# A change to a kernel

A Trainium2 kernel in Tile. Each change is traced through the code before it is run; then its result is given, and at the end why.

## The inputs

From the reference program:

~~~python
D_MODEL = 1024
BATCH = 1
SEQ = 1024
DEPTH = 1
PLE_DIM = 256
CONV_WIDTH = 512
CONV_GROUPS = 8
CONV_K = 3
N_HEADS = 8
N_KV_HEADS = 2
HEAD_DIM = 64
GROUP_SIZE = N_HEADS // N_KV_HEADS
ATTN_WIDTH = N_HEADS * HEAD_DIM
KV_WIDTH = N_KV_HEADS * HEAD_DIM
MIX_WIDTH = CONV_WIDTH + ATTN_WIDTH
N_BRANCH = 3
IN_COLS = 3 * CONV_WIDTH + ATTN_WIDTH + 2 * N_BRANCH * KV_WIDTH + N_BRANCH * N_HEADS
CMP_LEN = 32
CMP_STRIDE = 16
SEL_BLOCK = 64
N_SEL = 8
WINDOW = 512
Q_BLOCK = 128
D_FF = 2816
FFN_K = 3
ROPE_THETA = 10000.0
EPS = 1e-6
NEG = -1e30
SEL_FORCE = 1e4
kernel_name = 'hybrid_shortconv_nsa_convffn_ple'
_first_inputs = setup_inputs
_narrow_inputs = setup_inputs
~~~

The reference program's inputs, by name, type and shape:

~~~text
x: float32 [1, 1024, 1024]
p: float32 [1, 1, 1024, 256]
g_mix: float32 [1, 1024]
w_in: float32 [1, 1024, 2840]
w_conv_mix: float32 [1, 3, 512]
cmp_pe_k: float32 [1, 32, 64]
cmp_w1_k: float32 [1, 2048, 64]
cmp_w2_k: float32 [1, 64, 64]
cmp_pe_v: float32 [1, 32, 64]
cmp_w1_v: float32 [1, 2048, 64]
cmp_w2_v: float32 [1, 64, 64]
g_gn_conv: float32 [1, 512]
g_gn_attn: float32 [1, 512]
w_out: float32 [1, 1024, 1024]
g_ffn: float32 [1, 1024]
w_up: float32 [1, 1024, 5632]
w_ffn_conv: float32 [1, 3, 5632]
w_down: float32 [1, 2816, 1024]
g_ple: float32 [1, 1024]
w_ple_gate: float32 [1, 1024, 1024]
w_ple_proj: float32 [1, 256, 1024]
g_final: float32 [1024]
~~~

## The kernel

This version passes the check below. Parts that the changes do not touch are left out, as marked.

~~~python
import math
from contextlib import ExitStack
import numpy as np
import concourse.bass as bass
import concourse.tile as tile
from concourse import mybir
from concourse._compat import with_exitstack
F32 = mybir.dt.float32
F32R = mybir.dt.float32r
I32 = mybir.dt.int32
AF = mybir.ActivationFunctionType
ALU = mybir.AluOpType
AX = mybir.AxisListType
P = 128
S = 1024
D = 1024
KC = D // P
CW = 512
NH = 8
HD = 64
NG = 2
DFF = 2816
NF = DFF // P
NI = S // P
NEG = -1e30
EPS = 1e-6
SCALE = HD ** -0.5
GS = 2
V_MIX, V_FFN, V_PLE, V_FIN, V_GNC, V_GNA, V_CONV, V_FCONV = 0, 8, 16, 24, 32, 36, 40, 52
NV = 52 + 3 * 2 * NF
@with_exitstack
def hybrid_layer(ctx: ExitStack, tc: tile.TileContext, xT, pT, w_in, w_vg, w_out, w_up, w_down,
                 w_pg, w_pt, w_pp, g_fin, c_w1, c_pe, c_w2, vecs, rope, rope_c, wmask, cmask, cones, topk, eye, out, out2):
    nc = tc.nc
    load = nc.sync.dma_start
    const = ctx.enter_context(tc.tile_pool(name="const", bufs=1))
    small = ctx.enter_context(tc.tile_pool(name="small", bufs=2))
    pages = ctx.enter_context(tc.tile_pool(name="pages", bufs=1))
    psum = ctx.enter_context(tc.tile_pool(name="psum", bufs=1, space=bass.MemoryType.PSUM))
    dram = ctx.enter_context(tc.tile_pool(name="dram", bufs=1, space=bass.MemoryType.DRAM))
    mix, wstack = ExitStack(), ExitStack()
    mixp = mix.enter_context(tc.tile_pool(name="mix", bufs=1, side="right"))
    wpools = [wstack.enter_context(tc.tile_pool(name="weights", bufs=1))]
    def page(shape, name, dt=F32):
        return pages.tile(shape, dt, tag="pg", name=name, bufs=NPAGE)
    def wpage(shape, name, dt=F32):
        return wpools[-1].tile(shape, dt, tag="wt", name=name, bufs=NWT)
    def bank(name):
        return psum.tile([P, 512], F32, tag="pb", name=name, bufs=NPB)
    def sbank(name):
        return psum.tile([P, 512], F32, tag="sb", name=name, bufs=8 - NPB)
    def pair(name):
        return [sbank(f"{name}_0"), bank(f"{name}_1")]
    def f32(ap):
        return ap.bitcast(F32)
    def hs(hf):
        return slice(hf * 512, hf * 512 + 512)
    vec = const.tile([P, NV], F32, name="vec")
    load(vec, vecs)
    ident = const.tile([P, P], F32, name="ident")
    same = const.tile([P, P], F32, name="same")
    ones = const.tile([P, 2], F32, name="ones")
    nc.vector.memset(ones, 1.0)
    zero = const.tile([P, 1], F32, name="zero")
    nc.vector.memset(zero, 0.0)
    eps = const.tile([P, 1], F32, name="eps")
    nc.vector.memset(eps, EPS)
    warm = const.tile([P, 1], F32, name="warm")
    nc.scalar.activation(warm, zero, AF.Copy)
    def col(k):
        return vec[:, k:k + 1]
    lo_of = ["dve"]
    def split(x, hi, lo, hi_eng="act", lo_eng=None):
        if hi_eng == "act":
            nc.scalar.activation(hi, x, AF.Copy)
        else:
            nc.vector.tensor_copy(hi, x)
        (nc.gpsimd if (lo_eng or lo_of[0]) == "pool" else nc.vector).tensor_sub(lo, x, f32(hi))
    def split_gain(x, g, hi, lo):
        nc.scalar.activation(hi, x, AF.Copy, scale=g)
        nc.vector.scalar_tensor_tensor(lo, x, g, f32(hi), op0=ALU.mult, op1=ALU.subtract)
    opool = []
    order, src_of, raw_of, parts_of, got, sent = [], {}, {}, {}, [0], [0]
    hold = {"out00", "up0"}
    with_raw = {}
    def plan(key, src, n):
        order.append(key)
        src_of[key] = (src, n)
    def fetch(upto):
        while got[0] < min(upto, len(order)) and order[got[0]] not in hold:
            key = order[got[0]]
            got[0] += 1
            src, n = src_of[key]
            if key.startswith("out"):
                raw = opool[0].tile([P, n], F32, tag="or", name=f"{key}_r", bufs=2)
            else:
                raw = wpools[-1].tile([P, n], F32, tag="wr", name=f"{key}_r", bufs=NWR)
            load(raw, src)
            raw_of[key] = raw
    def send(upto):
        fetch(upto)
        while sent[0] < min(upto, got[0]):
            key = order[sent[0]]
            sent[0] += 1
            n = src_of[key][1]
            raw = raw_of.pop(key)
            if key.startswith("out"):
                hi, lo = (opool[0].tile([P, n], F32R, tag="ot", name=f"{key}_{u}", bufs=4) for u in "hl")
            else:
                hi = wpage([P, n], f"{key}_h", F32R)
                lo = wpage([P, n], f"{key}_l", F32R)
            split(raw, hi, lo, lo_eng="pool" if key.startswith("up") else None)
            parts_of[key] = (hi, lo)
            if key in with_raw:
                with_raw[key](raw)
    def weights(key, width=P, ahead=None):
        send(order.index(key) + 1 + (AHEAD if ahead is None else ahead))
        hi, lo = parts_of.pop(key)
        n = src_of[key][1] // width
        return [[t[:, k * width:(k + 1) * width] for k in range(n)] for t in (hi, lo)]
    def mm3(ps, wh, wl, mh, ml, start, stop):
        nc.tensor.matmul(ps, wh, mh, start=start, stop=False)
        nc.tensor.matmul(ps, wh, ml, start=False, stop=False)
        nc.tensor.matmul(ps, wl, mh, start=False, stop=stop)
    def proj(w, mov, ps_of, halves=(0, 1)):
        wh, wl = w
        mh, ml = mov
        n = len(wh)
        for hf in halves:
            for k in range(n):
                mm3(ps_of(hf), wh[k], wl[k], mh[k][:, hs(hf)], ml[k][:, hs(hf)], k == 0, k == n - 1)
    def both(ps):
        return lambda hf: ps[hf]
    def each(fn, out_, ps, *more):
        for hf in range(2):
            fn(out_[:, hs(hf)], ps[hf], *[m[:, hs(hf)] for m in more])
    def sumsq(acc, x, first, name, eng=None):
        if first:
            nc.scalar.activation(acc, x, AF.Square)
        else:
            sq = page([P, x.shape[-1]], name + "sq")
            nc.scalar.activation(sq, x, AF.Square)
            (eng or nc.vector).tensor_add(acc, acc, sq)
    def rsqrt(ms, n, name, eng=None):
        v = eng or nc.vector
        f = ms.shape[-1]
        if name not in NEWTON:
            rs = small.tile([P, 32], F32, tag="rr", name=name + "rr", bufs=1)[:, 0:f]
# ... lines 149 to 151 left out
        bits = small.tile([P, 32], I32, tag="nb", name=name + "nb", bufs=1)[:, 0:f]
        x, y = (small.tile([P, 32], F32, tag="n" + u, name=name + "n" + u, bufs=1)[:, 0:f] for u in "xy")
# ... lines 154 to 157 left out
        for _ in range(3):
# ... lines 159 to 162 left out
    def rstd_steps(res, accs, n, name, room=page, also=None):
        t = accs[0].shape[-1]
        f = t // 32
        reds = []
        for q, acc in enumerate(accs):
            tr = page([P, t], f"{name}tr{q}")
            nc.vector.transpose(tr, acc)
            red = page([P, f], name + "red1") if q else small.tile([P, 32], F32, tag="red", name=name + "red", bufs=1)
            nc.vector.tensor_reduce(red[:, 0:f], tr.rearrange("p (f b) -> p f b", b=32), axis=AX.X, op=ALU.add)
            reds.append(red)
        yield
        ps = bank(name + "s")
        for q, red in enumerate(reds):
            nc.tensor.matmul(ps[:, 0:f], same, red[:, 0:f], start=q == 0, stop=q == len(reds) - 1)
        rs = rsqrt(ps[:, 0:f], n, name)
        rb = room([P, t], name + "rb")
        nc.vector.transpose(rb, rs.unsqueeze(2).to_broadcast([P, f, 32]))
        res.append(rb)
        if also:
            also(rs)
        yield
    def rstd_rows(accs, n, name, also=None):
        res = []
        for _ in rstd_steps(res, accs, n, name, page, also):
            pass
        return res[0]
    def plan_in(t):
        plan(f"in{t}", w_in[t], KC * P)
    for t in (0, 1, 2, 3, 4, 5):
        plan_in(t)
# ... lines 193 to 196 left out
    for a in range(0, KC, 3):
        n = min(3, KC - a) * 280
        plan(f"vg{a}", w_vg[:, a * 280:a * 280 + n], n)
    for j in range(4):
        for t in (16 + j, 8 + j, 12 + j):
            plan_in(t)
    for part in range(2):
        for c in range(KC):
            plan(f"out{part}{c}", w_out[c][:, part * 512:part * 512 + 512], 512)
    groups = [list(range(a, min(a + GS, NF))) for a in range(0, NF, GS)]
    for n in range(len(groups) + 1):
        if n < len(groups):
            for j in groups[n]:
                plan(f"up{2 * j}", w_up[2 * j], KC * P)
                plan(f"up{2 * j + 1}", w_up[2 * j + 1], KC * P)
        if n:
            for j in groups[n - 1]:
                plan(f"down{j}", w_down[j], D)
    for c in range(KC):
        plan(f"pg{c}", w_pg[c], KC * P)
    for q in range(2):
        for kk in range(4):
            plan(f"pt{q}{kk}", w_pt[q, kk], KC * P)
    xh, xl = [], []
    xacc = page([P, S], "xacc")
    pa = pair("ka")
    pb = pair("kb")
    xts = [page([P, S], f"xt{k}") for k in range(KC)]
    first = []
    for t in range(2):
        raw = wpools[-1].tile([P, KC * P], F32, tag="wr", name=f"in{t}_r", bufs=NWR)
# ... lines 228 to 231 left out
    def first_load(t, u):
        load(first[t][0][:, cut[u]], w_in[t][:, cut[u]])
    def first_split(t, u):
        split(*[v[:, cut[u]] for v in first[t]], hi_eng=("dve", "act")[u])
# ... lines 236 to 271 left out
        for (wh, wl), ps in ((wa, pa), (wb, pb)):
            for hf in range(2):
                mm3(ps[hf], wh[k], wl[k], xh[k][:, hs(hf)], xl[k][:, hs(hf)], k == 0, k == KC - 1)
    rstd = const.tile([P, NI], F32, name="rstd")
    def columns(rs):
        for g in range(4):
            sl = slice(32 * g, 32 * g + 32)
            nc.scalar.activation(rstd[sl], rs[sl, g::4], AF.Copy)
    rb = rstd_rows([xacc], D, "x", columns)
    nc.vector.tensor_mul(cosr, cosr, rb)
    nc.gpsimd.tensor_mul(sinr, sinr, rb)
    def rope_pair(pa, pb, name):
        o1, o2, m1, m2 = (page([P, S], name + q) for q in ("o1", "o2", "m1", "m2"))
        each(nc.vector.tensor_mul, o1, pa, cosr)
        each(nc.vector.tensor_mul, o2, pa, sinr)
        each(nc.vector.tensor_mul, m1, pb, sinr)
        each(nc.vector.tensor_mul, m2, pb, cosr)
        nc.vector.tensor_sub(o1, o1, m1)
        nc.vector.tensor_add(o2, o2, m2)
        h1, l1, h2, l2 = (page([P, S], name + q, F32R) for q in ("h1", "l1", "h2", "l2"))
        split(o1, h1, l1, lo_eng="pool")
        split(o2, h2, l2, lo_eng="pool")
        return [h1, h2, l1, l2]
    ks = [page([P, S], f"ks{g}", F32R) for g in range(NG)]
    kw = [mixp.tile([P, NI, 192], F32R, name=f"kw{g}") for g in range(NG)]
# ... lines 297 to 302 left out
    LP = S + 16
    cmp_stack = ExitStack()
    cmpp = cmp_stack.enter_context(tc.tile_pool(name="cmpp", bufs=1, side="right"))
    ckb = cmpp.tile([P, 2, 64], F32, name="ckb")
    load(ckb, rope_c)
    vc = mixp.tile([P, NG, HD], F32, name="vc")
    nc.vector.memset(vc, 0.0)
    def cmp_proj(kind):
        n = "kv"[kind] + "cmp"
        pk = pair(n)
        proj(weights(f"in{2 + kind}"), xm, both(pk))
        kv = page([P, S], n + "kv")
        each(nc.vector.tensor_mul, kv, pk, rb)
        kh = page([P, S], n + "kh", F32R)
        kl = page([P, S], n + "kl", F32R)
        split(kv, kh, kl)
        return kh, kl
    def pe_part(kind):
        n = "kv"[kind] + "cmp"
        pe = cmpp.tile([P, 16], F32, name=n + "pe")
        load(pe, c_pe[kind])
        w1s[kind] = cmpp.tile([P, HD], F32, name=n + "w1s")
        def run(raw):
            w1p = page([P, 16, HD], n + "w1p")
            nc.vector.tensor_mul(w1p, raw.rearrange("p (q d) -> p q d", d=HD), pe.unsqueeze(2).to_broadcast([P, 16, HD]))
            nc.vector.tensor_reduce(w1s[kind], w1p.rearrange("p q d -> p d q"), axis=AX.X, op=ALU.add)
        with_raw[f"c1{kind}"] = run
# ... lines 330 to 332 left out
    def stack(kind, kh, kl):
        n = "kv"[kind] + "cmp"
        st = []
        for q, o in enumerate((kh, kl)):
            s = cmpp.tile([P, NG, LP], F32R, tag="kst", name=f"{n}st{q}", bufs=2)
            nc.vector.tensor_copy(s[:, :, S - 1:], zero.unsqueeze(2).to_broadcast([P, NG, LP - S + 1]))
            for g in range(NG):
                load(f32(s)[0:64, g, 0:S], f32(o)[64 * g:64 * g + 64, :])
                load(f32(s)[64:128, g, 0:S - 1], f32(o)[64 * g:64 * g + 64, 1:])
            st.append(s)
        return st
    def compress(kind, st):
# ... lines 345 to 353 left out
        bias = cmpp.tile([64, 1], F32, tag="b", name=n + "b")
        nc.vector.tensor_copy(bias, pbias[0:64, 0:1])
        hid = cmpp.tile([64, P], F32, tag="hid", name=n + "hid")
        nc.scalar.activation(hid, ph[0:64, 0:P], AF.Silu, bias=bias)
        hh = cmpp.tile([64, P], F32R, tag="hh", name=n + "hh")
        hl = cmpp.tile([64, P], F32R, tag="hl", name=n + "hl")
        split(hid, hh, hl, lo_eng="dve")
        w2 = cmpp.tile([64, 2 * P], F32, tag="w2", name=n + "w2")
        load(w2, c_w2[kind])
        w2h = cmpp.tile([64, 2 * P], F32R, tag="w2h", name=n + "w2h")
        w2l = cmpp.tile([64, 2 * P], F32R, tag="w2l", name=n + "w2l")
        split(w2, w2h, w2l, lo_eng="dve")
        po = bank(n + "o")
        if kind == 0:
# ... lines 368 to 370 left out
            ta = cmpp.tile([P, NG, 64], F32, name="kca")
# ... lines 372 to 377 left out
            kch = cmpp.tile([P, NG, 64], F32R, name="kch")
            kcl = cmpp.tile([P, NG, 64], F32R, name="kcl")
# ... lines 380 to 389 left out
    qd = dram.tile([P, NG, 4, S], F32, name="qd")
    def queries(g, between=None):
        ps = []
        for q in range(2):
            t = pair(f"q{g}{q}")
            proj(weights(f"in{4 + 2 * g + q}"), xm, both(t))
            ps.append(t)
            if between and q == 0:
                between()
        parts = rope_pair(ps[0], ps[1], f"q{g}")
        send(sent[0] + 2)
        for q, o in enumerate(parts):
            load(qd[32 * q:32 * q + 32, g].rearrange("r a t -> a r t"), f32(o))
# ... lines 403 to 409 left out
    halves = mix.enter_context(tc.tile_pool(name="halves", bufs=1, side="right"))
    def half(shape, name, dt=F32):
        return halves.tile(shape, dt, tag="hp", name=name, bufs=NHALF)
    vsw = [page([P, 4, 256], f"vsw{k}") for k in range(2)]
    gates = mixp.tile([P, NI, NH, 3], F32, name="gates")
    wvh, wvl = [], []
    for a in range(0, KC, 3):
        wh, wl = weights(f"vg{a}", width=280)
# ... lines 418 to 420 left out
        sl = slice(i * P, (i + 1) * P)
# ... lines 422 to 429 left out
    def q_load(i):
        b = Block()
        b.i = i
        b.tok = slice(i * P, (i + 1) * P)
# ... lines 434 to 439 left out
        b.stat = mixp.tile([P, 11, NH], F32, bufs=2, tag="stat", name=f"stat{i}")
# ... lines 441 to 443 left out
    wm = mixp.tile([P, 640], F32, name="wm")
    load(wm, wmask)
    cm = mixp.tile([P, NI, 64], F32, name="cm")
    load(cm, cmask)
    c01 = mixp.tile([P, 64], F32, name="c01")
    load(c01, cones)
    tk = mixp.tile([P, 2, 4, 16], F32, name="tk")
    load(tk, topk)
    def bc(ap, n):
        return ap.unsqueeze(2).to_broadcast([P, ap.shape[1], n])
    def evac(out_, in_):
        return nc.scalar.activation(out_, in_, AF.Copy)
    def score(b, ps, h, segs):
        for c0, n, k in segs:
            nc.tensor.matmul(ps[:, c0:c0 + n], b.qa[:, h, :], k, start=True, stop=False)
            nc.tensor.matmul(ps[:, c0:c0 + n], b.qb[:, h, :], k, start=False, stop=True)
    def factor(b, den, rec, branch, name):
        nc.vector.reciprocal(rec, den)
        cx = half([P, 4, NG, 64], f"{name}f{b.i}")
        for g in range(NG):
            nc.gpsimd.tensor_mul(cx[:, :, g, :], bc(rec[:, 4 * g:4 * g + 4], 64),
                                 bc(gates[:, b.i, 4 * g:4 * g + 4, branch], 64))
        return cx
    def nearest(b):
# ... lines 468 to 470 left out
        b.sc = mixp.tile([P, NH, 64], F32, bufs=2, tag="sc", name=f"sc{i}")
# ... lines 472 to 477 left out
        two = 2 if 2 * n + 128 <= 512 else 1
        for h in range(0, NH, two):
# ... lines 480 to 488 left out
            for k in range(two):
                if i == seq[0]:
                    w = spare[(h + k) // 2][:, (h + k) % 2, :]
                else:
                    w = probs.tile([P, 640], F32, tag="pw", name=f"pw{i}_{h + k}", bufs=NPW)
# ... lines 494 to 510 left out
    def soft(b, h):
        w = b.pw[h]
        nc.scalar.activation(w[:, :b.nw * P], w[:, :b.nw * P], AF.Exp, bias=b.M_W[:, h:h + 1], scale=-1.0,
                             accum_out=b.D_W[:, h:h + 1])
    def choose(b):
# ... lines 516 to 520 left out
        nc.scalar.activation(sc, sc, AF.Exp, scale=SCALE)
# ... lines 522 to 532 left out
        if i >= 4:
            imp = mixp.tile([P, NG, 64], F32, bufs=2, tag="imp", name=f"imp{i}")
            nc.vector.tensor_reduce(imp, sc.rearrange("p (g a) c -> p g c a", g=NG), axis=AX.X, op=ALU.add)
            s3 = mixp.tile([P, NG, 16], F32, bufs=2, tag="s3", name=f"s3{i}")
# ... lines 537 to 543 left out
            bias = b.bias = mixp.tile([P, NG, 16], F32, bufs=2, tag="selb", name=f"selb{i}")
            for g in range(NG):
                m8 = mixp.tile([P, 8], F32, bufs=2, tag="m8", name=f"m8{i}{g}")
# ... lines 547 to 573 left out
    def selected(b):
        i = b.i
        nk = (i + 1) * P
        b.ps = []
# ... lines 578 to 584 left out
        def soft(h):
            w = b.ps[h]
            nc.scalar.activation(w[:, :nk], w[:, :nk], AF.Exp, bias=b.M_S[:, h:h + 1], scale=-1.0,
                                 accum_out=b.D_S[:, h:h + 1])
        for h in range(NH):
            g = h // 4
            w = page([P, S], f"ps{i}_{h}") if i >= 4 or i == seq[0] else probs.tile([P, 640], F32, tag="pw", name=f"ps{i}_{h}", bufs=NPW)
            m = [3e38, 0.0]
            def part(c0, c1, in_, add, view):
                done = c1 == nk
                acc = (b.M_S if done else b.M_T if m[1] % 2 == 0 else b.M_U)[:, h:h + 1]
                nc.vector.tensor_tensor_reduce(out=view(w[:, c0:c1]), in0=view(in_), in1=add, op0=ALU.add, op1=ALU.min,
                                               scale=-SCALE, scalar=m[0], accum_out=acc)
                m[0] = acc
                m[1] += 1
# ... lines 600 to 618 left out
    SYNC = mybir.DependencyInfo(mybir.DependencyClass.Sync, mybir.DependencyReason.DATA)
    def block_out(b, probs, nblk, vals, name):
        py = b.py = bank(f"{name}y{b.i}")
        todo = []
        def product():
            n, pts, copies = todo.pop(0)
            first = None
            for g in range(NG):
                m = nc.tensor.matmul(py[64 * g:64 * g + 64, :], vals(n, g), pts[g], start=n == 0, stop=n == nblk - 1)
                if first is None:
                    first = m
                    tc.add_manual_dep(m.ins, copies[1].ins.name, SYNC, reason="both groups at once")
# ... lines 631 to 645 left out
    def scaled(b, py, c, name):
        cb = bank(f"{name}c{b.i}")
        for a in range(4):
            nc.tensor.transpose(cb[:, a * P:(a + 1) * P], c[:, a].rearrange("p g d -> p (g d)"), ident)
        cs = half([P, 512], f"{name}s{b.i}")
        evac(cs, cb)
        nc.vector.tensor_mul(cs, py, cs)
        return cs
# ... lines 654 to 665 left out
        py = bank(f"cy{i}")
# ... lines 667 to 669 left out
    def finish(b):
        yield from block_out(b, b.ps, b.i + 1, lambda n, g: vsw[n // 4][:, n % 4, 64 * g:64 * g + 64], "s")
        ys = scaled(b, b.py, b.cs, "s")
        for a in range(4):
            sl = slice(a * P, (a + 1) * P)
            nc.gpsimd.tensor_add(ya[a][:, b.tok], b.y[:, sl], ys[:, sl])
        yield
    def merge(*gens):
        todo = sorted((lo + (hi - lo) * k / n, q, gen) for q, (gen, n, lo, hi) in enumerate(gens) for k in range(n))
        for _, _, gen in todo:
            next(gen, None)
        for gen, *_ in gens:
            for _ in gen:
                pass
# ... lines 684 to 698 left out
    def some(gen, n):
        for _ in range(n):
            next(gen, None)
            yield
# ... lines 703 to 729 left out
        pb = [bank(f"cb{j}_{u}") for u in range(2)] if j == 3 else pair(f"cb{j}")
# ... lines 731 to 736 left out
    opool.append(ctx.enter_context(tc.tile_pool(name="outw", bufs=1)))
    probs = pstack.enter_context(tc.tile_pool(name="probs", bufs=1))
    ya = [page([P, S], f"ya{a}") for a in range(4)]
    hx, ah, al = [], [], []
    fill = conv_out()
    for n, i in enumerate(seq):
# ... lines 743 to 749 left out
        more = {2: (1, 2), 1: (2, 3), 0: (3, 3)}.get(i, (0, 0))
# ... lines 751 to 754 left out
        if nxt:
            gens = [(nearest(nxt), 4 if nxt.i > 2 and nxt.i not in GAP else 8, 0, 0.3), (choose(nxt), 6, 0.3, 0.8), (window(nxt), 9, 0.3, 0.8)] + gens
        merge(*gens)
        cur = nxt
    for _ in fill:
        pass
    aacc = page([P, S], "aacc")
    for a in range(4):
        ah.append(page([P, S], f"yah{a}", F32R))
        al.append(page([P, S], f"yal{a}", F32R))
        split_gain(ya[a], col(V_GNA + a), ah[a], al[a])
        sumsq(aacc, ya[a], a == 0, f"ya{a}")
    pstack.close()
    mix.close()
    ffn = ctx.enter_context(tc.tile_pool(name="ffn", bufs=1))
    wpools.append(ctx.enter_context(tc.tile_pool(name="weights2", bufs=1)))
    hold.clear()
    h, nh, nl = [], [], []
    facc = page([P, S], "facc")
    for c in range(KC):
        hc = ffn.tile([P, S], F32, name=f"h{c}")
        w = weights(f"out1{c}")
        pos = pair(f"oa{c}")
        proj(w, (ah, al), both(pos))
        if c == 0:
            arb = rstd_rows([aacc], CW, "an")
        for hf, po in enumerate(pos):
            nc.vector.tensor_mul(hc[:, hs(hf)], po, arb[:, hs(hf)])
            nc.vector.tensor_add(hc[:, hs(hf)], hc[:, hs(hf)], hx[c][:, hs(hf)])
        h.append(hc)
        a, b = page([P, S], f"nh{c}", F32R), page([P, S], f"nl{c}", F32R)
        split_gain(hc, col(V_FFN + c), a, b)
        nh.append(a)
        nl.append(b)
        sumsq(facc, hc, c == 0, f"f{c}", nc.gpsimd if c in (1, 3, 5) else None)
    lo_of[0] = "pool"
    frb = []
    acts = {}
    def up(j):
        uv = []
        for part in range(2):
            t = 2 * j + part
            pu = pair(f"u{t}")
            proj(weights(f"up{t}"), (nh, nl), both(pu))
            if not frb:
                frb.append(rstd_rows([facc], D, "fn"))
            xe = page([P, S + 2], f"xe{t}")
            nc.vector.memset(xe[:, 0:2], 0.0)
            each(nc.vector.tensor_mul, xe[:, 2:], pu, frb[0])
            u = page([P, S], f"uc{t}")
            tap = V_FCONV + 3 * t
            nc.vector.tensor_scalar(u, xe[:, 0:S], col(tap), None, op0=ALU.mult)
            nc.vector.scalar_tensor_tensor(u, xe[:, 1:S + 1], col(tap + 1), u, op0=ALU.mult, op1=ALU.add)
            nc.vector.scalar_tensor_tensor(u, xe[:, 2:S + 2], col(tap + 2), u, op0=ALU.mult, op1=ALU.add)
            uv.append(u)
        nc.scalar.activation(uv[0], uv[0], AF.Silu)
        nc.gpsimd.tensor_mul(uv[1], uv[0], uv[1])
        a = page([P, S], f"ah{j}", F32R)
        b = page([P, S], f"al{j}", F32R)
        split(uv[1], a, b, lo_eng="dve")
        acts[j] = (a, b)
    def down(js, after=None):
        ws = [weights(f"down{j}") for j in js]
        for c in range(KC):
            for hf in range(2):
                pd = bank(f"d{js[0]}_{c}{hf}")
                for (wh, wl), j in zip(ws, js):
                    mm3(pd, wh[c], wl[c], acts[j][0][:, hs(hf)], acts[j][1][:, hs(hf)], j == js[0], j == js[-1])
                nc.vector.tensor_add(h[c][:, hs(hf)], pd, h[c][:, hs(hf)])
            if after:
                after(c)
    for n, js in enumerate(groups):
        for j in js:
            up(j)
        if n:
            down(groups[n - 1])
    pth, ptl = [], []
    for k in range(2):
        raw = wpools[-1].tile([P, S], F32, tag="wr", name=f"ptr{k}", bufs=NWR)
        load(raw, pT[k])
        hi = page([P, S], f"pth{k}", F32R)
        lo = page([P, S], f"ptl{k}", F32R)
        split(raw, hi, lo)
        pth.append(hi)
        ptl.append(lo)
    wpp, wppt = [], []
    for q in range(2):
        raw = wpools[-1].tile([P, 8 * P], F32, tag="wr", name=f"ppr{q}", bufs=NWR)
        load(raw, w_pp[q])
        hi = page([P, 8 * P], f"pph{q}", F32R)
        lo = page([P, 8 * P], f"ppl{q}", F32R)
        split(raw, hi, lo)
        wppt.append((hi, lo))
        for c in range(4):
            wpp.append([[t[:, (2 * c + k) * P:(2 * c + k + 1) * P] for k in range(2)] for t in (hi, lo)])
    gh, gl = [], []
    gacc = page([P, S], "gacc")
    def to_gate(c):
        a, b = page([P, S], f"gh{c}", F32R), page([P, S], f"gl{c}", F32R)
        split_gain(h[c], col(V_PLE + c), a, b)
        gh.append(a)
        gl.append(b)
        sumsq(gacc, h[c], c == 0, f"g{c}", nc.gpsimd if c < 6 else None)
    down(groups[-1], to_gate)
    lo_of[0] = "dve"
    grb = []
    oacc = []
    late = range(LAST // P, NI)
    toks = {i: slice(i * P, (i + 1) * P) for i in late}
    def final(acc):
        res = []
        yield from rstd_steps(res, [acc], D, "on")
        for k in range(KC):
            o = h[k][:, 0:LAST]
            if k in POOLF:
                nc.gpsimd.tensor_mul(o, o, res[0])
            else:
                nc.vector.scalar_tensor_tensor(o, o, col(V_FIN + k), res[0], op0=ALU.mult, op1=ALU.mult)
            load(out[k], o)
            yield
    grb, hT = [], {}
    acc = page([P, LAST], "oacc")
    for c in range(KC):
        ws = (wpp[c], weights(f"pg{c}"))
        for u, sl in enumerate((slice(0, 512), slice(512, LAST))):
            n = sl.stop - sl.start
            name = f"{c}0{u}"
            room = (sbank, bank)[u]
            pp, pg = room("p" + name)[:, 0:n], room("g" + name)[:, 0:n]
            for ps, (wh, wl), (mh, ml) in ((pp, ws[0], (pth, ptl)), (pg, ws[1], (gh, gl))):
                for k in range(len(wh)):
                    mm3(ps, wh[k], wl[k], mh[k][:, sl], ml[k][:, sl], k == 0, k == len(wh) - 1)
            if not grb:
                grb.append(rstd_rows([gacc], D, "gn", columns))
            sg = page([P, n], "sg" + name)
            nc.vector.tensor_mul(sg, pg, grb[0][:, sl])
            nc.scalar.activation(sg, sg, AF.Sigmoid)
            nc.vector.tensor_mul(sg, pp, sg)
            nc.vector.tensor_add(h[c][:, sl], h[c][:, sl], sg)
        o = h[c][:, 0:LAST]
        sumsq(acc, o, c == 0, f"o{c}")
        if c in POOLF:
            nc.scalar.activation(o, o, AF.Copy, scale=col(V_FIN + c))
# ... lines 898 to 908 left out
    nxt = [1, 1, 1, 1, 1, 1, 2, 3]
    def more():
        for _ in range(nxt.pop(0) if nxt else 0):
            next(done, None)
    gt, yt, ot = ({i: page([P, D], f"{n}{i}") for i in late} for n in ("gt", "yt", "ot"))
    sqs = small.tile([P, 2 * 4], F32, tag="sqs", name="sqs", bufs=1)
    pieces = {(i, q): [(q * 512, 512)] for i in late for q in range(2)}
    pieces[late[-1], 1] = [(512, 256), (768, 256)]
    def product(ps, i, mov, w, c0, n, ks, k0, k1):
        for k in ks:
            wh, wl = w(k, c0, n)
            mm3(ps, mov[0][k][:, toks[i]], mov[1][k][:, toks[i]], wh, wl, k == k0, k == k1)
    def w_proj(k, c0, n):
        q, c = c0 // 512, c0 % 512 // P
        return [t.rearrange("p (c k n) -> p k c n", k=2, n=P)[:, k, c:c + n // P, :] for t in wppt[q]]
    def w_gate(k, c0, n):
        o = (k % 2) * 512 + c0 % 512
        return [t[0][:, o:o + n] for t in wgt[c0 // 512, k // 2]]
    def gated(i, c0, n, pp, pg, last):
        cs = slice(c0, c0 + n)
        g, y = gt[i][:, cs], hT[i][:, cs]
        nc.scalar.activation(g, pg, AF.Sigmoid, scale=rstd[:, i:i + 1])
# ... lines 931 to 944 left out
    def norm(i, n):
        sq = sqs[:, 4 * (i - late[0]):4 * (i - late[0]) + 4]
        rs = small.tile([P, 1], F32, tag="osum", name=f"osum{i}", bufs=1)
        nc.vector.tensor_reduce(rs, sq[:, 0:n], axis=AX.X, op=ALU.add)
        rs = rsqrt(rs, D, f"o{i}")
        a, b = hs(0), hs(1)
        nc.vector.tensor_scalar(ot[i][:, a], hT[i][:, a], rs, None, op0=ALU.mult)
        load(out2[:, i - late[0], a], ot[i][:, a])
        nc.scalar.activation(ot[i][:, b], hT[i][:, b], AF.Copy, scale=rs)
        load(out2[:, i - late[0], b], ot[i][:, b])
# ... lines 955 to 979 left out
    for _ in done:
        pass
LAST = 768
POOLF = (0, 1, 2, 4, 5, 6)
GAP = (1, 4, 5)
NEWTON = ("cn", "o6")
OUT2 = (P, (S - LAST) // P, D)
NPB, NPAGE, NWR, NWT, NPW, NHALF, AHEAD = 4, 29, 2, 8, 13, 8, 3
_NAMES = ["xT", "pT", "w_in", "w_vg", "w_out", "w_up", "w_down", "w_pg", "w_pt", "w_pp", "g_fin", "c_w1", "c_pe", "c_w2",
          "vecs", "rope", "rope_c", "wmask", "cmask", "cones", "topk", "eye"]
def _tables():
    f = np.float32
    inv = (f(10000.0) ** (-np.arange(0, HD, 2, dtype=f) / f(HD))).astype(f)
    pos = np.arange(S, dtype=f)
    ang = pos[None, :] * inv[:, None]
    rope = np.stack([np.tile(np.cos(ang), (4, 1)), np.tile(np.sin(ang), (4, 1))]).astype(f)
    cend = np.arange(64, dtype=f) * f(16) + f(31)
    ac = cend[None, :] * np.concatenate([inv, inv])[:, None]
    sign = np.where(np.arange(HD) < 32, -1.0, 1.0).astype(f)[:, None]
    rope_c = np.tile(np.stack([np.cos(ac), np.sin(ac) * sign], axis=1), (2, 1, 1)).astype(f)
    q = np.arange(P)[:, None]
    k = np.arange(P)[None, :]
    wm = np.zeros((P, 640), f)
    wm[:, 0:P] = np.where(k > q, 0.0, NEG)
    wm[:, 512:] = np.where(k <= q, 0.0, NEG)
    t = np.arange(S).reshape(NI, P)
    c = np.arange(64)
    ok = (c[None, None, :] * 16 + 31 <= t[:, :, None]) & (c < 63)
    cm = np.where(ok, 0.0, NEG).astype(f).transpose(1, 0, 2)
    cones = ok[0].astype(f)
    n = np.arange(16)
    tt = t[4:, :, None]
    valid = n * 64 <= tt
    cur = tt // 64
    forced = (n == 0) | (n == cur) | (n == cur - 1)
    add = np.where(valid, np.where(forced, 1e4, 0.0), NEG)
    topk = np.stack([valid.astype(f), add.astype(f)]).transpose(2, 0, 1, 3)
    return {"rope": rope, "rope_c": rope_c, "wmask": wm, "cmask": cm, "cones": cones, "topk": topk,
            "eye": np.stack([np.eye(P, dtype=f), np.tile(np.eye(32, dtype=f), (4, 4))])}
def _layout(x, p, g_mix, w_in, w_conv_mix, cmp_pe_k, cmp_w1_k, cmp_w2_k, cmp_pe_v, cmp_w1_v, cmp_w2_v,
# ... lines 1020 to 1024 left out
    o["pT"] = p.T.reshape(2, P, S)
    def tiles(w, cols):
        nk = w.shape[0] // P
        w = w[:, cols].reshape(nk, P, len(cols) // P, P)
        return w.transpose(2, 1, 0, 3).reshape(-1, P, nk * P)
# ... lines 1030 to 1033 left out
    gl = kv0 + 768
# ... lines 1035 to 1051 left out
    o["w_out"] = tiles(a(w_out)[0][rows], allc)
    up = np.concatenate([np.concatenate([np.arange(j * P, j * P + P), DFF + np.arange(j * P, j * P + P)])
                         for j in range(NF)])
    o["w_up"] = tiles(a(w_up)[0], up)
# ... lines 1056 to 1058 left out
    o["g_fin"] = np.tile(a(g_final)[None, :], (P, 1))
# ... lines 1060 to 1067 left out
        w2.append(np.concatenate([w, w, sw, sw], axis=1))
    o["c_w2"] = np.stack(w2)
    def pv(v):
        return a(v).reshape(-1, P).T
# ... lines 1072 to 1077 left out
def kernel(**inputs):
# ... lines 1079 to 1083 left out
    for name in _NAMES:
        v = np.ascontiguousarray(o[name])
        arrays[f"in_{name}_dram"] = v
        args.append(nc.dram_tensor(f"in_{name}_dram", v.shape, mybir.dt.from_np(v.dtype), kind="ExternalInput").ap())
    for k, shape in enumerate(((KC, P, LAST), OUT2)):
        args.append(nc.dram_tensor(f"out_{k}_dram", shape, F32, kind="ExternalOutput").ap())
# ... lines 1090 to 1097 left out
~~~

## The check

Each version is built for the chip and then run in the instruction-level simulator with its race detector on. The run must end, and the outputs must be finite and agree with the reference within bounds. A version can fail by a data race, a semaphore race, a deadlock, NaN or inf, wrong values, a read of memory that it has not written, or a refusal by the build. The simulator fills memory that was never written with NaN and refuses most reads of bytes that still belong to an earlier tile. Tile gives a tile its slot at its first write; tiles of one tag take their slots in the order in which the code first writes them, while other ready work may be reordered; a deadlock over slots is found when the kernel is built.

## Change 1, to the kernel above

~~~diff
--- before.py
+++ after.py
@@ -25,7 +25,6 @@
 NEG = -1e30
 EPS = 1e-6
 SCALE = HD ** -0.5
-GS = 2
 V_MIX, V_FFN, V_PLE, V_FIN, V_GNC, V_GNA, V_CONV, V_FCONV = 0, 8, 16, 24, 32, 36, 40, 52
 NV = 52 + 3 * 2 * NF
 @with_exitstack
@@ -44,7 +43,11 @@
     def page(shape, name, dt=F32):
         return pages.tile(shape, dt, tag="pg", name=name, bufs=NPAGE)
     def wpage(shape, name, dt=F32):
-        return wpools[-1].tile(shape, dt, tag="wt", name=name, bufs=NWT)
+        tag, bufs = ("wt", NWT) if len(wpools) == 1 else ("fp", NFP)
+        return wpools[-1].tile(shape, dt, tag=tag, name=name, bufs=bufs)
+    def rawpage(shape, name):
+        tag, bufs = ("wr", NWR) if len(wpools) == 1 else ("fp", NFP)
+        return wpools[-1].tile(shape, F32, tag=tag, name=name, bufs=bufs)
     def bank(name):
         return psum.tile([P, 512], F32, tag="pb", name=name, bufs=NPB)
     def sbank(name):
@@ -81,7 +84,7 @@
         nc.vector.scalar_tensor_tensor(lo, x, g, f32(hi), op0=ALU.mult, op1=ALU.subtract)
     opool = []
     order, src_of, raw_of, parts_of, got, sent = [], {}, {}, {}, [0], [0]
-    hold = {"out00", "up0"}
+    hold = {"out00", "down00"}
     with_raw = {}
     def plan(key, src, n):
         order.append(key)
@@ -94,7 +97,7 @@
             if key.startswith("out"):
                 raw = opool[0].tile([P, n], F32, tag="or", name=f"{key}_r", bufs=2)
             else:
-                raw = wpools[-1].tile([P, n], F32, tag="wr", name=f"{key}_r", bufs=NWR)
+                raw = rawpage([P, n], f"{key}_r")
             load(raw, src)
             raw_of[key] = raw
     def send(upto):
@@ -109,7 +112,7 @@
             else:
                 hi = wpage([P, n], f"{key}_h", F32R)
                 lo = wpage([P, n], f"{key}_l", F32R)
-            split(raw, hi, lo, lo_eng="pool" if key.startswith("up") else None)
+            split(raw, hi, lo, lo_eng="pool" if key.startswith(("out1", "out2")) else None)
             parts_of[key] = (hi, lo)
             if key in with_raw:
                 with_raw[key](raw)
@@ -118,10 +121,10 @@
         hi, lo = parts_of.pop(key)
         n = src_of[key][1] // width
         return [[t[:, k * width:(k + 1) * width] for k in range(n)] for t in (hi, lo)]
-    def mm3(ps, wh, wl, mh, ml, start, stop):
-        nc.tensor.matmul(ps, wh, mh, start=start, stop=False)
-        nc.tensor.matmul(ps, wh, ml, start=False, stop=False)
-        nc.tensor.matmul(ps, wl, mh, start=False, stop=stop)
+    def mm3(ps, wh, wl, mh, ml, start, stop, **more):
+        nc.tensor.matmul(ps, wh, mh, start=start, stop=False, **more)
+        nc.tensor.matmul(ps, wh, ml, start=False, stop=False, **more)
+        nc.tensor.matmul(ps, wl, mh, start=False, stop=stop, **more)
     def proj(w, mov, ps_of, halves=(0, 1)):
         wh, wl = w
         mh, ml = mov
@@ -181,9 +184,9 @@
         if also:
             also(rs)
         yield
-    def rstd_rows(accs, n, name, also=None):
+    def rstd_rows(accs, n, name, also=None, room=page):
         res = []
-        for _ in rstd_steps(res, accs, n, name, page, also):
+        for _ in rstd_steps(res, accs, n, name, room, also):
             pass
         return res[0]
     def plan_in(t):
@@ -200,18 +203,12 @@
     for j in range(4):
         for t in (16 + j, 8 + j, 12 + j):
             plan_in(t)
-    for part in range(2):
+    for part, cols in enumerate((0, 512, 512)):
         for c in range(KC):
-            plan(f"out{part}{c}", w_out[c][:, part * 512:part * 512 + 512], 512)
-    groups = [list(range(a, min(a + GS, NF))) for a in range(0, NF, GS)]
-    for n in range(len(groups) + 1):
-        if n < len(groups):
-            for j in groups[n]:
-                plan(f"up{2 * j}", w_up[2 * j], KC * P)
-                plan(f"up{2 * j + 1}", w_up[2 * j + 1], KC * P)
-        if n:
-            for j in groups[n - 1]:
-                plan(f"down{j}", w_down[j], D)
+            plan(f"out{part}{c}", w_out[c][:, cols:cols + 512], 512)
+    for hf in range(2):
+        for j in range(NF):
+            plan(f"down{hf}{j}", w_down[j], D)
     for c in range(KC):
         plan(f"pg{c}", w_pg[c], KC * P)
     for q in range(2):
@@ -758,79 +755,185 @@
         cur = nxt
     for _ in fill:
         pass
-    aacc = page([P, S], "aacc")
-    for a in range(4):
-        ah.append(page([P, S], f"yah{a}", F32R))
-        al.append(page([P, S], f"yal{a}", F32R))
-        split_gain(ya[a], col(V_GNA + a), ah[a], al[a])
-        sumsq(aacc, ya[a], a == 0, f"ya{a}")
     pstack.close()
     mix.close()
-    ffn = ctx.enter_context(tc.tile_pool(name="ffn", bufs=1))
-    wpools.append(ctx.enter_context(tc.tile_pool(name="weights2", bufs=1)))
-    hold.clear()
-    h, nh, nl = [], [], []
-    facc = page([P, S], "facc")
-    for c in range(KC):
-        hc = ffn.tile([P, S], F32, name=f"h{c}")
-        w = weights(f"out1{c}")
-        pos = pair(f"oa{c}")
-        proj(w, (ah, al), both(pos))
-        if c == 0:
-            arb = rstd_rows([aacc], CW, "an")
-        for hf, po in enumerate(pos):
-            nc.vector.tensor_mul(hc[:, hs(hf)], po, arb[:, hs(hf)])
-            nc.vector.tensor_add(hc[:, hs(hf)], hc[:, hs(hf)], hx[c][:, hs(hf)])
-        h.append(hc)
-        a, b = page([P, S], f"nh{c}", F32R), page([P, S], f"nl{c}", F32R)
-        split_gain(hc, col(V_FFN + c), a, b)
-        nh.append(a)
-        nl.append(b)
-        sumsq(facc, hc, c == 0, f"f{c}", nc.gpsimd if c in (1, 3, 5) else None)
-    lo_of[0] = "pool"
-    frb = []
-    acts = {}
+    wpools.append(ctx.enter_context(tc.tile_pool(name="ffn", bufs=1, reuse_waits="tile")))
+    hd = dram.tile([KC, P, S], F32, name="hd")
+    ad = dram.tile([NF, P, S], F32, name="ad")
+    h = hx
+    def both_parts(name):
+        t = page([P, 2, 512], name, F32R)
+        return t[:, 0], t[:, 1]
+    ups = {}
+    def up_weights(j):
+        g, v, t = (rawpage([P, S], f"u{q}r{j}") for q in "gvt")
+        load(g, w_up[2 * j])
+        load(v, w_up[2 * j + 1])
+        one, two = hs(0), hs(1)
+        nc.vector.tensor_add(t[:, two], v[:, one], v[:, two])
+        nc.vector.tensor_add(t[:, one], g[:, one], t[:, two])
+        nc.vector.tensor_add(v[:, one], g[:, one], v[:, one])
+        parts = []
+        for q, x in (("g", g), ("t", t), ("v", v)):
+            hi, lo = (wpage([P, S], f"u{q}{u}{j}", F32R) for u in "hl")
+            split(x, hi, lo)
+            parts.append((hi, lo))
+        nc.vector.tensor_add(g[:, two], g[:, two], t[:, one])
+        last = wpage([P, 2, 512], f"ua{j}", F32R)
+        split(g[:, two], last[:, 0], last[:, 1])
+        (gh_, gl_), (th_, tl_), (vh_, vl_) = parts
+        ups[j] = {1: (gh_[:, one], gl_[:, one]), 2: (gh_[:, two], gl_[:, two]), 6: (th_[:, one], tl_[:, one]),
+                  5: (th_[:, two], tl_[:, two]), 7: (vh_[:, one], vl_[:, one]), 4: (vh_[:, two], vl_[:, two]),
+                  3: (last[:, 0], last[:, 1])}
+    fsum = {}
+    def out_half(hf):
+        tok = hs(hf)
+        acc = page([P, 512], f"aacc{hf}")
+        for a in range(4):
+            sumsq(acc, ya[a][:, tok], a == 0, f"ya{hf}{a}")
+        arb = rstd_rows([acc], CW, f"an{hf}")
+        ah, al = [], []
+        for a in range(4):
+            y = ya[a][:, tok]
+            nc.vector.scalar_tensor_tensor(y, y, col(V_GNA + a), arb, op0=ALU.mult, op1=ALU.mult)
+            hi, lo = both_parts(f"yan{hf}{a}")
+            split(y, hi, lo)
+            ah.append(hi)
+            al.append(lo)
+        acc = fsum[hf] = page([P, 512], f"facc{hf}")
+        for c in range(KC):
+            wh, wl = weights(f"out{2 - hf}{c}")
+            po = bank(f"oa{hf}{c}")
+            for k in range(4):
+                mm3(po, wh[k], wl[k], ah[k], al[k], k == 0, k == 3)
+            hc = h[c][:, tok]
+            nc.vector.tensor_add(hc, po, hc)
+            sumsq(acc, hc, c == 0, f"f{hf}{c}")
+            load(hd[c][:, tok], hc)
+    out_half(1)
+    up_weights(0)
+    out_half(0)
+    up_weights(1)
+    mov = {n: [] for n in range(1, 8)}
+    def moving(n, x, k):
+        hi, lo = both_parts(f"m{n}{k}")
+        split(x, hi, lo)
+        mov[n].append((hi, lo))
+    def normed(k, hf, rb):
+        x = h[k][:, hs(hf)]
+        nc.vector.scalar_tensor_tensor(x, x, col(V_FFN + k), rb, op0=ALU.mult, op1=ALU.mult)
+        return x
+    def temp(name):
+        return opool[0].tile([P, 512], F32, tag="ot", name=name, bufs=4)
+    rb = rstd_rows([fsum[1]], D, "fn1")
+    x12, x22 = ([normed(k + 4 * q, 1, rb) for k in range(4)] for q in range(2))
+    for k in range(4):
+        moving(3, x22[k], k)
+        t = rawpage([P, 512], f"t7{k}")
+        nc.vector.tensor_sub(t, x22[k], x12[k])
+        moving(7, t, k)
+    rb = rstd_rows([fsum[0]], D, "fn0")
+    x11 = [normed(k, 0, rb) for k in range(4)]
+    for k in range(4):
+        moving(1, x11[k], k)
+    x21 = [normed(k + 4, 0, rb) for k in range(4)]
+    for k in range(4):
+        moving(2, x21[k], k)
+    for k in range(4):
+        t = x11[k]
+        nc.vector.tensor_sub(t, x11[k], x12[k])
+        moving(5, t, k)
+    for k in range(4):
+        t = x12[k]
+        nc.vector.scalar_tensor_tensor(t, x11[k], -1.0, x22[k], op0=ALU.mult, op1=ALU.subtract)
+        moving(6, t, k)
+        nc.vector.tensor_add(x21[k], x21[k], t)
+        moving(4, x21[k], k)
+    def product(ps, j, n, start=True):
+        wh, wl = ups[j][n]
+        for k in range(4):
+            sl = slice(k * P, (k + 1) * P)
+            mm3(ps, wh[:, sl], wl[:, sl], mov[n][k][0], mov[n][k][1], start and k == 0, k == 3,
+                skip_group_check=not start)
     def up(j):
-        uv = []
-        for part in range(2):
-            t = 2 * j + part
-            pu = pair(f"u{t}")
-            proj(weights(f"up{t}"), (nh, nl), both(pu))
-            if not frb:
-                frb.append(rstd_rows([facc], D, "fn"))
-            xe = page([P, S + 2], f"xe{t}")
-            nc.vector.memset(xe[:, 0:2], 0.0)
-            each(nc.vector.tensor_mul, xe[:, 2:], pu, frb[0])
-            u = page([P, S], f"uc{t}")
-            tap = V_FCONV + 3 * t
-            nc.vector.tensor_scalar(u, xe[:, 0:S], col(tap), None, op0=ALU.mult)
+        a, b, c, d = bank(f"ua{j}"), sbank(f"ub{j}"), bank(f"uc{j}"), sbank(f"ud{j}")
+        e1, e2, e3 = (temp(f"e{q}{j}") for q in range(3))
+        xg, xv = (rawpage([P, S + 2], f"x{q}{j}") for q in "gv")
+        nc.vector.memset(xg[:, 0:2], 0.0)
+        nc.vector.memset(xv[:, 0:2], 0.0)
+        lo, hi = slice(2, 514), slice(514, 1026)
+        product(a, j, 1)
+        nc.scalar.activation(e1, a, AF.Copy)
+        product(b, j, 2)
+        nc.vector.tensor_add(xg[:, lo], b, e1)
+        product(a, j, 6, False)
+        nc.scalar.activation(e2, a, AF.Copy)
+        product(c, j, 5)
+        product(a, j, 7, False)
+        nc.scalar.activation(e3, a, AF.Copy)
+        nc.vector.scalar_tensor_tensor(xv[:, hi], c, -1.0, e3, op0=ALU.mult, op1=ALU.subtract)
+        product(d, j, 4)
+        nc.vector.tensor_sub(xv[:, lo], d, e3)
+        product(c, j, 3, False)
+        nc.vector.tensor_add(xg[:, hi], c, e2)
+        ups.pop(j)
+        us = []
+        for part, xe in enumerate((xg, xv)):
+            u = rawpage([P, S], f"uc{part}{j}")
+            tap = V_FCONV + 3 * (2 * j + part)
+            nc.scalar.activation(u, xe[:, 0:S], AF.Copy, scale=col(tap))
             nc.vector.scalar_tensor_tensor(u, xe[:, 1:S + 1], col(tap + 1), u, op0=ALU.mult, op1=ALU.add)
             nc.vector.scalar_tensor_tensor(u, xe[:, 2:S + 2], col(tap + 2), u, op0=ALU.mult, op1=ALU.add)
-            uv.append(u)
-        nc.scalar.activation(uv[0], uv[0], AF.Silu)
-        nc.gpsimd.tensor_mul(uv[1], uv[0], uv[1])
-        a = page([P, S], f"ah{j}", F32R)
-        b = page([P, S], f"al{j}", F32R)
-        split(uv[1], a, b, lo_eng="dve")
-        acts[j] = (a, b)
-    def down(js, after=None):
-        ws = [weights(f"down{j}") for j in js]
+            us.append(u)
+        nc.scalar.activation(us[0], us[0], AF.Silu)
+        nc.vector.tensor_mul(us[1], us[0], us[1])
+        load(ad[j], us[1])
+    for j in range(NF):
+        up(j)
+        if j + 2 < NF:
+            up_weights(j + 2)
+    hold.clear()
+    h = [rawpage([P, S], f"h{c}") for c in range(KC)]
+    for c in range(KC):
+        load(h[c], hd[c])
+    gh, gl, grb = [], [], []
+    for c in range(KC):
+        gh.append(page([P, S], f"gh{c}", F32R))
+        gl.append(page([P, S], f"gl{c}", F32R))
+    def columns_of(hf):
+        def run(rs):
+            for g in range(4):
+                sl = slice(32 * g, 32 * g + 32)
+                nc.scalar.activation(rstd[sl, 4 * hf:4 * hf + 4], rs[sl, g::4], AF.Copy)
+        return run
+    def acts_half(hf, j):
+        raw = page([P, 512], f"ar{hf}{j}")
+        load(raw, ad[j][:, hs(hf)])
+        hi, lo = both_parts(f"a{hf}{j}")
+        split(raw, hi, lo)
+        return hi, lo
+    def down(hf):
+        tok = hs(hf)
+        pd = [(bank if c % 2 else sbank)(f"d{hf}{c}") for c in range(KC)]
+        acts = {j: acts_half(hf, j) for j in range(2)}
+        for j in range(NF):
+            if j + 2 < NF:
+                acts[j + 2] = acts_half(hf, j + 2)
+            wh, wl = weights(f"down{hf}{j}", ahead=2)
+            mh, ml = acts.pop(j)
+            for c in range(KC):
+                mm3(pd[c], wh[c], wl[c], mh, ml, j == 0, j == NF - 1)
+        acc = page([P, 512], f"gacc{hf}")
         for c in range(KC):
-            for hf in range(2):
-                pd = bank(f"d{js[0]}_{c}{hf}")
-                for (wh, wl), j in zip(ws, js):
-                    mm3(pd, wh[c], wl[c], acts[j][0][:, hs(hf)], acts[j][1][:, hs(hf)], j == js[0], j == js[-1])
-                nc.vector.tensor_add(h[c][:, hs(hf)], pd, h[c][:, hs(hf)])
-            if after:
-                after(c)
-    for n, js in enumerate(groups):
-        for j in js:
-            up(j)
-        if n:
-            down(groups[n - 1])
+            x = h[c][:, tok]
+            nc.vector.tensor_add(x, pd[c], x)
+            split_gain(x, col(V_PLE + c), gh[c][:, tok], gl[c][:, tok])
+            sumsq(acc, x, c == 0, f"g{hf}{c}")
+        return acc
+    gaccs = [down(hf) for hf in range(2)]
     pth, ptl = [], []
     for k in range(2):
-        raw = wpools[-1].tile([P, S], F32, tag="wr", name=f"ptr{k}", bufs=NWR)
+        raw = rawpage([P, S], f"ptr{k}")
         load(raw, pT[k])
         hi = page([P, S], f"pth{k}", F32R)
         lo = page([P, S], f"ptl{k}", F32R)
@@ -839,7 +942,7 @@
         ptl.append(lo)
     wpp, wppt = [], []
     for q in range(2):
-        raw = wpools[-1].tile([P, 8 * P], F32, tag="wr", name=f"ppr{q}", bufs=NWR)
+        raw = rawpage([P, 8 * P], f"ppr{q}")
         load(raw, w_pp[q])
         hi = page([P, 8 * P], f"pph{q}", F32R)
         lo = page([P, 8 * P], f"ppl{q}", F32R)
@@ -847,18 +950,6 @@
         wppt.append((hi, lo))
         for c in range(4):
             wpp.append([[t[:, (2 * c + k) * P:(2 * c + k + 1) * P] for k in range(2)] for t in (hi, lo)])
-    gh, gl = [], []
-    gacc = page([P, S], "gacc")
-    def to_gate(c):
-        a, b = page([P, S], f"gh{c}", F32R), page([P, S], f"gl{c}", F32R)
-        split_gain(h[c], col(V_PLE + c), a, b)
-        gh.append(a)
-        gl.append(b)
-        sumsq(gacc, h[c], c == 0, f"g{c}", nc.gpsimd if c < 6 else None)
-    down(groups[-1], to_gate)
-    lo_of[0] = "dve"
-    grb = []
-    oacc = []
     late = range(LAST // P, NI)
     toks = {i: slice(i * P, (i + 1) * P) for i in late}
     def final(acc):
@@ -872,7 +963,7 @@
                 nc.vector.scalar_tensor_tensor(o, o, col(V_FIN + k), res[0], op0=ALU.mult, op1=ALU.mult)
             load(out[k], o)
             yield
-    grb, hT = [], {}
+    hT = {}
     acc = page([P, LAST], "oacc")
     for c in range(KC):
         ws = (wpp[c], weights(f"pg{c}"))
@@ -885,9 +976,11 @@
                 for k in range(len(wh)):
                     mm3(ps, wh[k], wl[k], mh[k][:, sl], ml[k][:, sl], k == 0, k == len(wh) - 1)
             if not grb:
-                grb.append(rstd_rows([gacc], D, "gn", columns))
+                both_rb = page([P, S], "gnrb")
+                for hf, acc_ in enumerate(gaccs):
+                    grb.append(rstd_rows([acc_], D, f"gn{hf}", columns_of(hf), lambda *_: both_rb[:, hs(hf)]))
             sg = page([P, n], "sg" + name)
-            nc.vector.tensor_mul(sg, pg, grb[0][:, sl])
+            nc.vector.tensor_mul(sg, pg, grb[u][:, 0:n])
             nc.scalar.activation(sg, sg, AF.Sigmoid)
             nc.vector.tensor_mul(sg, pp, sg)
             nc.vector.tensor_add(h[c][:, sl], h[c][:, sl], sg)
@@ -982,9 +1075,9 @@
 LAST = 768
 POOLF = (0, 1, 2, 4, 5, 6)
 GAP = (1, 4, 5)
-NEWTON = ("cn", "o6")
+NEWTON = ("cn", "an1", "o6")
 OUT2 = (P, (S - LAST) // P, D)
-NPB, NPAGE, NWR, NWT, NPW, NHALF, AHEAD = 4, 29, 2, 8, 13, 8, 3
+NPB, NPAGE, NWR, NWT, NFP, NPW, NHALF, AHEAD = 4, 29, 2, 8, 18, 13, 8, 3
 _NAMES = ["xT", "pT", "w_in", "w_vg", "w_out", "w_up", "w_down", "w_pg", "w_pt", "w_pp", "g_fin", "c_w1", "c_pe", "c_w2",
           "vecs", "rope", "rope_c", "wmask", "cmask", "cones", "topk", "eye"]
 def _tables():
~~~

### Trace

1. Hunks in order.
- `GS` and `groups` are removed. `wpage` and the new `rawpage` use tag `fp` (NFP = 18) once a second weight pool exists.
- `hold` names `down00`. The Pool lo-split moves from `up` keys to `out1`/`out2` keys.
- `mm3` takes `**more`; `rstd_rows` takes `room`.
- The plan has `out0`, `out1`, `out2` (the last two on the same columns), then `down{hf}{j}`; `up` keys are gone.
- The FFN front is rewritten: one pool `ffn`, DRAM tiles `hd` and `ad`, out-projection per token half, a seven-product block scheme in `up`, and `down` per half over eight PSUM banks.
- The gate norm is per half, through `both_rb` and `columns_of`. `NEWTON` gains `an1`.

2. Weight algebra. Let G1, G2, V1, V2 be the K halves of the two tiles. `t[:, two]` = V1+V2, `t[:, one]` = G1+V1+V2, and then `v[:, one]` = G1+V1. The first of these reads v before it is overwritten. The last part is G2+G1+V1+V2, written into `g[:, two]` after g was split. Keys: 1=G1, 2=G2, 6=G1+V1+V2, 5=V1+V2, 7=G1+V1, 4=V2, 3=the full sum.

3. Moving operands. m3=X22, m7=X22-X12, m1=X11, m2=X21. m5 = X11-X12, stored over x11. m6 is `(x11*-1)-x22`; does it need the old x11? With the overwritten value it is X12-X11-X22, stored over x12. m4 = X21+X12-X11-X22.

4. Outputs.
- Gate low: P1+P2 = G1X11+G2X21, right.
- Gate high: (P1+P6)+(P5+P3). X11 terms: G1 - (G1+V1+V2) + (V1+V2) = 0. X12: (G1+V1+V2)-(V1+V2) = G1. X22: -(G1+V1+V2)+(G2+G1+V1+V2) = G2. Right.
- Value high: -P5-(P1+P6+P7). X12: (V1+V2)-(G1+V1+V2)+(G1+V1) = V1. X22: (G1+V1+V2)-(G1+V1) = V2. X11: -(V1+V2)-G1+(G1+V1+V2) = 0. Right.
- Value low: P4-(P1+P6+P7). X21: V2. X11: -V2-G1+(G1+V1+V2) = V1. X12: V2+(G1+V1)-(G1+V1+V2) = 0. X22: -V2+(G1+V1+V2)-(G1+V1) = 0. Right.

5. PSUM in `up`. `a` receives P1 with start, is copied to e1, receives P6 without start, is copied, and then receives P7. Can the bits be cleared between? The Trainium skill's PSUM page says `first_mm` clears a whole bank. Here a, b, c, d are four separate full-bank tiles, two per tag of four, so no other start reaches a's bank. Engine reads leave the bits alone. c goes P5, read, P3 in the same way. Tile orders each copy before the next matmul on that bank. Each DVE instruction has one PSUM input. `skip_group_check` is passed as true only to the continuing products; the builder's treatment of that keyword is not printed.

6. Page slots, 29. Before m5, m3, m7, m1, m2 hold 16 and hx holds 8, giving 24; both rb tiles are dead after their last `normed`. m5 makes 28 and m60 makes 29. Who frees a slot for m40? h[0] contains x11[0] and x12[0], whose last reader is `tensor_add(x21[k], x21[k], t)`, before m40's first write. m40 takes it, and its splits are the last reads of h[4], so m61 gets that slot. k=3 follows the same pattern and ends at 28. The fit is exact and every release is earlier in the program. `up` uses no page.

7. fp slots, 18. `up_weights` makes 3 raws and 7 lasting tiles. Sets 0 and 1 peak at 7+10 = 17, then hold 14. `t7` adds up to four, each freed by its split. up(0) writes xg, xv, uc0, uc1: 14+4 = 18. `up_weights(2)` wants ten more; they come from set 0 and those four, all released by earlier program work. A middle trip is alike, and the last two add no set.

8. fp in the tail. h holds 8. The first `down00` fetches three raws before their splits: 8+3+6 = 17. Could raws queued before hi/lo of one tag lock? Only if the raws, with the tiles still held, leave too few slots for a split's hi and lo. Later calls fetch one or two: at pg0, 8+4+2+4 = 18. For `pt`, h 8 and four q=0 keys 8 leave two; pt10 parts wait for q=0 products, which need no later fp tile in the printed helpers. The collecting lines are left out.

9. ot slots, 4. Out keys take two each, as before; `temp` takes three per j in write order, after every out key. `fetch` stops at `down00` until `hold.clear()`.

10. PSUM in `down`. Eight pd tiles take 4 sb and 4 pb, first written in order c=0..7 at j=0. Nothing else wants a bank until they are evacuated, and down(1) reuses them after those reads.

11. Pages in the tail. gh/gl take 16, pth/ptl 4, pph/ppl 4, gaccs 2: 26. A `tr` makes 27, and `both_rb` 28 at most while one lives. Later both_rb, oacc, sg and sq reach 28.

12. DRAM. hd is stored from h before `normed` overwrites it; Tile keeps that write-after-read. Both halves are stored before `load(h[c], hd[c])`. `load(ad[j], us[1])` precedes each half's read by a tracked dependency. No DRAM bytes are read unwritten.

13. Norms. t=512 gives f=16, and `rs[sl, g::4]` gives four columns into `rstd[sl, 4*hf:4*hf+4]`, matching token 128i+32g+r. The `room` lambda runs inside its own trip, so `hf` is right. `grb[1][:, 0:256]` covers tokens 512..767. `an1` takes the Newton route at f=16, under the 32 columns; its lines are left out.

14. Space, in bytes, rounding to 32. pages 29×4128 = 119,712; outw 6×2048 = 12,288; fp 18×4128 = 74,304; const about 1,920; small about 704. The sum is 208,928 against about 208 KiB. The replaced pools held 73,728, so growth is 576.

15. Names. A wpage and a bank are both `ua{j}`, and `uc10` occurs twice. Objects in Python stay distinct; whether the builder minds equal names is not shown, nor is `reuse_waits="tile"`. `product` is redefined only after the `up` calls. Key strings such as `down011` and `down11` are distinct.

16. Legality. Both `last` halves are written as F32R by ACT and DVE; `bitcast` on slices already occurs. Pool works only on SBUF in the out splits.

17. Weighing. No fault is established. The riskiest new access is the continued accumulation in `a` across reads, closed by its own bank and by the dependency on `nc.scalar.activation(e1, a, AF.Copy)`. Next is the 29-slot fit, closed by h[k]'s last read in `tensor_add(x21[k], x21[k], t)`. Residual risk lies in the unseen builder options and tail lines. The forecast is a pass.

Verdict before the run: it passes the check (chance of passing: 77 in 100).

### Result

The version passed the check. It also gave the right result on a Trainium2 chip.

## Why change 1 passed

A near version deadlocked:

~~~text
DeadlockException: Deadlock detected!
Tile sg500_10870 (needed by I-10871, InstTensorTensor from kernel.py::981) is waiting for a slot of tag 'pg' of pool 'pages' (bufs=29); all of that tag's slots are held by gh0_8650, gh1_8652, gh2_8654, gh3_8656, gh4_8658, gh5_8660, gh6_8662, gh7_8664, gl0_8651, gl1_8653, gl2_8655, gl3_8657, gl4_8659, gl5_8661, gl6_8663, gl7_8665, gn0rb_10406, gn1rb_10421, hT6_10639, hT7_10819, oacc_10352, pph0_10342, pph1_10348, ppl0_10343, ppl1_10349, pth0_10330, pth1_10336, ptl0_10331, ptl1_10337.
[cut]
~~~

From that version to this one (the hunks that bear on the fault; 4 others are left out):

~~~diff
--- before.py
+++ after.py
@@ -185,7 +185,7 @@
             also(rs)
         yield
-    def rstd_rows(accs, n, name, also=None):
+    def rstd_rows(accs, n, name, also=None, room=page):
         res = []
-        for _ in rstd_steps(res, accs, n, name, page, also):
+        for _ in rstd_steps(res, accs, n, name, room, also):
             pass
         return res[0]
@@ -976,6 +977,7 @@
                     mm3(ps, wh[k], wl[k], mh[k][:, sl], ml[k][:, sl], k == 0, k == len(wh) - 1)
             if not grb:
+                both_rb = page([P, S], "gnrb")
                 for hf, acc_ in enumerate(gaccs):
-                    grb.append(rstd_rows([acc_], D, f"gn{hf}", columns_of(hf)))
+                    grb.append(rstd_rows([acc_], D, f"gn{hf}", columns_of(hf), lambda *_: both_rb[:, hs(hf)]))
             sg = page([P, n], "sg" + name)
             nc.vector.tensor_mul(sg, pg, grb[u][:, 0:n])
~~~

The tightest printed place is the page pool in the tail (`NPAGE` = 29). The near version called `rstd_rows([acc_], D, f"gn{hf}", columns_of(hf))`, so each half took its own page. The message names both, `gn0rb` and `gn1rb`. With gh/gl 16, pth/ptl 4, pph/ppl 4, `oacc` 1 and `hT6`, `hT7` 2, that is 29, and `sg500` found no slot. Tile found the cycle while building, so no program came out.

This version writes `both_rb = page([P, S], "gnrb")` once and passes `lambda *_: both_rb[:, hs(hf)]` as the new `room` argument of `rstd_rows`. Each half-width result lands in its half of one page: 28 held, and `sg500` takes the 29th. A later `sg` or `sumsq` page follows the previous one's last read. The passing kernel before the change also held a single page here, `grb.append(rstd_rows([gacc], D, "gn", columns))`.

The rule is the checker's: a tile waits for a slot of its tag, and a cycle is refused at build. The count comes from the message and the code. The allocation of `hT` is left out.

The trace in hindsight. Step 11 touched the deciding place but did not close it: "Later both_rb, oacc, sg and sq reach 28". The message shows `hT6` and `hT7` are pages too, so the peak is 24 + 2 + 2 + 1 = 29.
Step 7: "peak at 7+10 = 17" is 16, since v's last read precedes `last`. "14+4 = 18" is 14+2 = 16, since set 0 is dead before the first `u`.
Step 8: "8+3+6 = 17" is 8+1+6 = 15, and "8+4+2+4 = 18" is 8+4+1+4 = 17, as each raw ends at its split.
Steps 8, 11 and 13 leaned on left-out lines. The pass settles the step 15 doubts on equal names and `reuse_waits`, and step 5's on `skip_group_check`.

To carry over. When one full-width result is split into halves that each call an allocator of the same tag, recount the tag's live tiles at its tightest later point, with long-lived tiles of other stages; a half-width tile still takes a whole slot.
